# A change to a kernel

A Trainium2 kernel in raw Bass. Each change is traced through the code before it is run; then its result is given, and at the end why.

## The inputs

From the reference program:

~~~python
D_MODEL = 1024
BATCH = 1
SEQ = 128
DEPTH = 1
DEC_BATCH = 1
DEC_SEQ = 512
PAST_LEN = 128
GRID_W = 64
N_FOUR_GROUPS = 4
FOUR_GROUP = 128
FOUR_W = N_FOUR_GROUPS * FOUR_GROUP
N_HEADS = 4
HEAD_K = 128
HEAD_V = 128
HGRN_K_W = N_HEADS * HEAD_K
HGRN_V_W = N_HEADS * HEAD_V
D_FF = 2816
CHUNK = 32
N_MOD = 9
EPS = 1e-6
IN_COLS = FOUR_W + 3 * HGRN_K_W + 2 * HGRN_V_W + 2 * D_MODEL
kernel_name = "hybrid_fnet_hgrn2_macaron_diffusion_step"
_drawn_inputs = setup_inputs
def setup_inputs(seed: int = 0) -> dict:
    key = jax.random.key(seed)
    ks = jax.random.split(key, 17)
    n = jax.random.normal
    f32 = jnp.float32
    return {
        "x_prompt": n(ks[0], (BATCH, SEQ, D_MODEL), f32),
        "x_sample": n(ks[1], (DEC_BATCH, DEC_SEQ, D_MODEL), f32),
        "state_hgrn": 0.5 * n(ks[2], (DEC_BATCH, DEPTH, 2, N_HEADS, HEAD_K, HEAD_V), f32),
        "c": n(ks[3], (DEC_BATCH, D_MODEL), f32),
        "c_ctx": n(ks[4], (D_MODEL,), f32),
        "w_mod": 0.5 * D_MODEL ** -0.5 * n(ks[5], (DEPTH, D_MODEL, N_MOD * D_MODEL), f32),
        "b_mod": 0.01 * n(ks[6], (DEPTH, N_MOD * D_MODEL), f32),
        "norm_pre": 1.0 + 0.05 * n(ks[7], (DEPTH, 3, D_MODEL), f32),
        "norm_post": 1.0 + 0.05 * n(ks[8], (DEPTH, 3, D_MODEL), f32),
        "ffn_w_in": D_MODEL ** -0.5 * n(ks[9], (DEPTH, 2, D_MODEL, 2 * D_FF), f32),
        "ffn_w_out": D_FF ** -0.5 * n(ks[10], (DEPTH, 2, D_FF, D_MODEL), f32),
        "w_in": D_MODEL ** -0.5 * n(ks[11], (DEPTH, D_MODEL, IN_COLS), f32),
        "w_four": FOUR_W ** -0.5 * n(ks[12], (DEPTH, FOUR_W, D_MODEL), f32),
        "hgrn_gain": 1.0 + 0.05 * n(ks[13], (DEPTH, HGRN_V_W), f32),
        "w_hgrn": HGRN_V_W ** -0.5 * n(ks[14], (DEPTH, HGRN_V_W, D_MODEL), f32),
        "w_out": D_MODEL ** -0.5 * n(ks[15], (DEPTH, D_MODEL, D_MODEL), f32),
        "lb_logits": 0.5 * n(ks[16], (DEPTH + 1, 2, HGRN_K_W), f32),
    }
def setup_inputs(seed=0):
    import zlib
    import numpy as np
    out = dict(_drawn_inputs(seed))
    spreads = {}
    factors = {'state_hgrn': 8.0, 'norm_post': 3.451, 'hgrn_gain': 6.248}
    for name, (base, spread) in spreads.items():
        noise = np.random.default_rng([zlib.crc32(name.encode()), seed]).standard_normal(out[name].shape)
        drawn = base * np.exp(spread * noise) if base else spread * noise
        out[name] = __import__('jax').numpy.asarray(drawn.astype(out[name].dtype))
    for name, factor in factors.items():
        out[name] = (out[name] * factor).astype(out[name].dtype)
    return out
~~~

## The kernel

This version passes the check below. Parts that the changes do not touch are left out, as marked.

~~~python
import concourse.bass as bass
from concourse import mybir
P = 128
D = 1024
KT = D // P
CTX, LAT = 128, 512
T = CTX + LAT
HALF = T // 2
QT = T // 4
NCH = T // P
DFF = 2816
FT = DFF // P
NH = 4
NMOD = 9
EPS = 1e-6
TB = T * 4
WIDE = 512
W_IN_Q, W_IN_ZF, W_IN_ZB, W_IN_V, W_IN_G, W_IN_GA, W_IN_GB = 512, 1024, 1536, 2048, 2560, 3072, 4096
fp32 = mybir.dt.float32
fp32r = mybir.dt.float32r
u8 = mybir.dt.uint8
ACT = mybir.ActivationFunctionType
# ... lines 23 to 49 stand in the diff
MERGE += [("br", n) for n in range(EARLY_GATES)]
MERGE += [(kind, n) for n in range(EARLY_GATES, KT) for kind in ("ga", "gb", "br")]
MOD_EARLY = 4
MOD_LATE = NMOD * D // 512 - MOD_EARLY
MOD_LATE_FREE = MOD_LATE
KEYS = [(0, 0), (0, 1), (0, 2), (0, 3), (1, 0), (1, 2), (1, 3), (1, 4)]
HB = 33
NEAR = 5
NLAT = 8 * HB
NF = NLAT + CTX
def plan():
    base, buf, free, order, need, fresh = {}, [], [], [], [], []
    held, landed = {}, {}
    for name, count, ring, again in STAGES:
        base[name] = len(buf)
        for n in range(count):
            i = len(buf)
            s = ring[n % len(ring)]
            buf.append(s)
            if again:
                free.append(None)
                order.append(order[i - count])
                need.append(None)
            else:
                free.append(held.get(s, -1))
                if name in SEVENTHS:
                    order.append(None)
                else:
                    order.append(len(fresh))
                    fresh.append(i)
                two_loads = name[:2] in ("vu", "wo") or name[:3] == "out" or (name == "merge" and MERGE[n][0] == "br")
                landed[s] = landed.get(s, 0) + (32 if two_loads else 16)
                need.append(landed[s])
            held[s] = i
    base["end"] = len(buf)
    half = FT // 2
    for f in ("0", "1"):
        free[base[f"out{f}A"] + 3] = base[f"out{f}A"] - 1
        free[base[f"out{f}B"] + 1] = base[f"out{f}A"] + half + 5
        free[base[f"out{f}B"] + 2] = base[f"out{f}A"] + half + 9
    for n, k in ((0, 11), (2, 14), (4, 17), (6, 21), (7, 21)):
        free[base["vuA"] + n] = base["out0B"] + half + k // 2
# ... lines 92 to 101 stand in the diff
                       t_const, t_dft, t_mask, y_prompt, y_sample, new_state):
    BASE, BUF, FREE, ORDER, NEED, FRESH = plan()
    FIRST_LO = [(0, 0), (1, 0), (2, 0), (0, 1), (1, 1), (2, 1)]
    LO_DVE = [BASE["out0B"] + m for m in (3, 7, 10, 13, 17)]
    LO_DVE += [BASE["out1B"] + m for m in (3, 6, 9, 12, 15, 18, 20, 21)]
    top = [(nc.sbuf_base + 31) // 32 * 32]
    def place(name, shape, dtype, at=None):
        size = mybir.dt.size(dtype)
        for n in shape[1:]:
            size *= n
        if at is None:
            at = top[0]
            top[0] = (at + size + 31) // 32 * 32
        return nc.alloc_sbuf_tensor_at(name, shape, dtype, offset=at)
    XTOK = place("XTOK", [P, NCH, D], fp32)
    h_at = top[0]
    Hhi = place("Hhi", [P, KT, T], fp32r)
    Hlo = place("Hlo", [P, KT, T], fp32r)
    YB = place("YB", [P, KT, T], fp32, at=h_at)
    HL32 = place("HL32", [P, KT, T], fp32, at=h_at + KT * TB)
    mid_at = top[0]
    Mhi = place("Mhi", [P, FT, T], fp32r)
    Mlo = place("Mlo", [P, FT, T], fp32r)
    M32 = place("M32", [P, FT, T], fp32, at=mid_at)
    slab_at = [top[0] + 8192 * s for s in range(3)]
    top[0] += 3 * 8192
    TT = [place(f"TT{s}", [P, T], fp32) for s in (0, 1)]
    tt2_at = top[0]
    TT.append(place("TT2", [P, T], fp32))
    ident = place("ident", [P, P + 32], fp32)
    ones_d = place("ones_d", [P, 32], fp32)
    SEL = place("SEL", [P, 4, P], fp32)
    RQ = place("RQ", [P, QT], fp32)
    VA = place("VA", [P, 120], fp32)
    VB = place("VB", [P, 36], fp32)
    MV = place("MV", [P, NMOD * KT, 2], fp32)
    Avec = place("Avec", [P, 3, KT, 2], fp32)
    Gvec = place("Gvec", [P, 3, KT, 2], fp32)
    LB = place("LB", [P, 5, 8], fp32)
    ST = place("ST", [P, 8, NCH], fp32)
    spare = place("spare", [P, 4], fp32)
    near_mask = place("near_mask", [P, NEAR, 32], u8)
    GROW = place("GROW", [48, P], fp32)
    assert top[0] <= nc.sbuf_usable_end, (top[0], nc.sbuf_usable_end)
    def tile_at(n):
        return mid_at + n * TB
    def slab_buffer(name, at, row=P):
        step = KT * P * 4 if row == P else P * 4
        hi = place(f"{name}_hi", [P, KT, row], fp32r, at=at)
        lo = place(f"{name}_lo", [P, KT, row], fp32r, at=at + step)
        full = place(f"{name}_in", [P, KT, row], fp32, at=at + step)
        return hi[:, :, 0:P], lo[:, :, 0:P], full[:, :, 0:P]
    FIXED = [slab_buffer(f"W{s}", slab_at[s]) for s in range(3)]
    FIXED.append(slab_buffer("W3", h_at + KT * TB, T))
    FIXED += [slab_buffer(f"W{s}", tile_at(n), T) for s, n in ((4, FT + 4), (5, FT + 12))]
    KEPT = {
        "vuA": [slab_buffer(f"V{n}", tile_at(8) + 8192 * n) for n in range(5)],
        "woA": [slab_buffer(f"O{n}", at) for n, at in enumerate(
            (tile_at(20), tile_at(31), tile_at(31) + 8192, tile_at(24), tile_at(24) + 8192))],
        "in1A": [slab_buffer(f"I{n}", at) for n, at in enumerate(
# ... lines 162 to 167 stand in the diff
    RING = [(place(f"S_hi{n}", [P, KH, P], fp32r, at=ring_at + 4096 * n),
             place(f"S_lo{n}", [P, KH, P], fp32r, at=ring_at + 4096 * n + 2048),
             place(f"S_in{n}", [P, KH, P], fp32, at=ring_at + 4096 * n + 2048)) for n in range(4)]
    W = []
    for name, count, _, _ in STAGES:
        W += [FIXED[s] if s < 6 else EXTRA if s == 11 else SEVENTH if s == 12 else KEPT[name][s - 6] for s in BUF[len(W):len(W) + count]]
    JUNK = place("JUNK", [P, WIDE], fp32, at=tt2_at)
    DFTS = place("DFTS", [P, 512], fp32, at=tt2_at)
    XH = place("XH", [P, KT, T], fp32, at=tile_at(0))
    rowsA = place("rowsA", [120, P], fp32, at=tile_at(8))
    rowsB = place("rowsB", [36, P], fp32, at=tile_at(8) + 512)
    modrow = [place(f"modrow{r}", [P, 512], fp32, at=tile_at(8) + 1024 + 2048 * r) for r in range(2)]
    late_at = [tile_at(MOD_LATE_FREE), tile_at(FT + MOD_LATE_FREE)]
    early_at = late_at[0] + 16384 + 2 * 2048
    modw = [place(f"modw{s}", [P, KT, 512], fp32, at=at)
            for s, at in enumerate((h_at + KT * TB, early_at, early_at + 16384, early_at + 2 * 16384))]
    modl = [place(f"modl{s}", [P, KT, 512], fp32, at=late_at[s]) for s in (0, 1)]
    modrowl = place("modrowl", [P, 512], fp32, at=late_at[0] + 16384)
    S2 = place("S2", [P, KT, 62], fp32, at=late_at[0] + 16384 + 2048)
    VT = place("VT", [P, NCH, WIDE], fp32, at=tile_at(0))
    UT = place("UT", [P, NCH, WIDE], fp32, at=tile_at(4))
    QD = place("QD", [P, 2, 2, T], fp32, at=tile_at(8))
    KD = place("KD", [P, 2, 2, T], fp32, at=tile_at(12))
    FD = place("FD", [P, 2, 2, T], fp32, at=tile_at(16))
    GT = place("GT", [P, NH, T], fp32, at=tile_at(20))
    AT = place("AT", [P, T], fp32, at=tile_at(24))
    UM = place("UM", [P, 2, WIDE], fp32, at=tile_at(24))
    KX = [place(f"KX{n}", [P, T], fp32, at=tile_at(25 + n)) for n in range(2)]
    OSQ = place("OSQ", [P, T], fp32, at=tile_at(27))
    ATN = place("ATN", [P, NCH, 32], fp32, at=tile_at(27))
    KTOK = place("KTOK", [P, 8, P], fp32, at=tile_at(28))
# ... lines 199 to 244 left out
    def sem(name):
        if name not in sems:
            sems[name] = nc.alloc_semaphore(name)
        return sems[name]
# ... lines 249 to 252 left out
    OUT_A, OUT_B = ("out0A", "woA", "out1A"), ("out0B", "woB", "out1B")
# ... lines 254 to 265 left out
    def y_need(b, t, blk):
        grp = int(t > 2)
        if t in (2, 4):
            return slab_done, BASE[out_stage(b, grp)] + (blk + 1) * out_slabs(b)
# ... lines 270 to 276 left out
    def level_ap(tensor, hd, first, tokens, h):
        base = tensor[:, 0, hd % 2, first:first + tokens]
        return bass.AP(base.tensor, base.offset,
# ... lines 280 to 282 left out
    def ring_entries():
        s1, s2, s4, spare_one = 0, 1, 2, 3
        entries = []
        for _ in range(SEVEN):
# ... lines 287 to 293 left out
    def seven_slabs(f, p):
        i = BASE[SEVENTHS[f]] + 2 * p
# ... lines 296 to 303 left out
    def _(sp):
        sp.dma_start(XTOK[:, 0, :], x_prompt[0]).then_inc(sem("x_in0"), 16)
        for t in range(1, NCH):
            sp.dma_start(XTOK[:, t, :], x_sample[0, (t - 1) * P:t * P, :]).then_inc(sem(f"x_in{t}"), 16)
        wm = w_mod[0].rearrange("(k p) n -> p k n", p=P)
        def load_early_mod(i):
            n = MOD_ROUNDS[i // 2][i % 2]
            sp.dma_start(modw[i][:, :, :], wm[:, :, n * 512:(n + 1) * 512]).then_inc(sem(f"modw_in{i}"), 16)
        def load(i, k0, kn, src):
            if FREE[i] >= 0:
                sp.wait_ge(slab_done, FREE[i] + 1)
            sp.dma_start(W[i][2][:, k0:k0 + kn, :], src).then_inc(raw_full[BUF[i]], 16)
        def load_wide(i, w, k, first_col):
            if FREE[i] >= 0:
                sp.wait_ge(slab_done, FREE[i] + 1)
            s = BUF[i]
            for kk in range(2):
                sp.dma_start(W[i][2][:, 4 * kk:4 * kk + 4, :],
                             w[:, k + kk, first_col:first_col + WIDE].rearrange("p (b c) -> p b c", c=P))\
                    .then_inc(raw_full[s], 16)
        def load_mod(i):
            s = int(i == 1)
            sp.dma_start(modl[s][:, :, :], wm[:, :, (MOD_EARLY + i) * 512:(MOD_EARLY + i + 1) * 512])\
                .then_inc(sem(f"modl_in{s}"), 16)
        def load_pair(first, w, j):
            load(first, 0, KT, w[:, :, j * P:(j + 1) * P])
            load(first + 1, 0, KT, w[:, :, DFF + j * P:DFF + (j + 1) * P])
        def load_gains(b):
            sp.wait_ge(sem("g_out"), 16)
            sp.wait_ge(slab_done, BASE[OUT_A[b]] + (0 if b == 1 else 1))
            for cnd in range(2):
                src = bass.AP(g_rows.tensor, g_rows.offset + (16 * b + cnd) * P, [[0, P], [2 * P, KT], [1, P]])
                sp.dma_start(gains_of(cnd), src).then_inc(sem("g_in"), 16)
            if b == 0:
                sp.dma_start(YB[:, 0:7, tile_cols(4)], t_mask).then_inc(sem("mask_in"), 16)
        def load_out(b, grp, w):
            i = BASE[out_stage(b, grp)]
            n = out_slabs(b)
            for m in range(2 * n):
                if grp == 0 and m == (4 if b == 1 else 8):
                    load_gains(b)
                load_wide(i + m, w, 2 * (m % n), m // n * WIDE)
        w0 = ffn_w_in[0, 0].rearrange("(k p) n -> p k n", p=P)
        def load_in0(n):
            first_col = n // 2 * P + n % 2 * DFF
            load(n, 0, KT, w0[:, :, first_col:first_col + P])
        load_early_mod(0)
        load_early_mod(1)
        for n in range(3):
            load_in0(n)
        load_early_mod(2)
        load_early_mod(3)
        load_in0(3)
        load_mod(0)
        sp.wait_ge(sem("mod_mm"), MOD_EARLY)
        load_mod(1)
# ... lines 360 to 373 stand in the diff
        load_out(0, 0, wo0)
        load_out(0, 1, wo0)
        wi = w_in[0].rearrange("(k p) n -> p k n", p=P)
        for m in range(8):
            load_wide(BASE["vuA"] + m, wi, 2 * (m % 4), (W_IN_V, 0)[m // 4])
        sp.wait_ge(sem("y_ss"), y_seq(0, 4, 1) + 1)
        sp.dma_start(DFTS[:, :], t_dft[:, 0:512]).then_inc(sem("dft_in"), 16)
        sp.dma_start(DFTL[:, :, :], t_dft[:, 512:512 + 8 * 512].rearrange("p (a b) -> p a b", b=512))\
            .then_inc(sem("dft_in"), 16)
        for hd in range(NH):
            for m, first_col in enumerate((W_IN_Q, W_IN_ZF, W_IN_ZB, W_IN_G)):
                at = first_col + hd * P
                load(BASE["heads"] + 4 * hd + m, 0, KT, wi[:, :, at:at + P])
        w4 = w_four[0].rearrange("(k p) n -> p k n", p=P)
        wh = w_hgrn[0].rearrange("(k p) n -> p k n", p=P)
        for m, (kind, n) in enumerate(MERGE):
            i = BASE["merge"] + m
            cols = slice(n * P, (n + 1) * P)
            if kind == "br":
                load(i, 0, NH, w4[:, :, cols])
                load(i, NH, NH, wh[:, :, cols])
            else:
                at = n * P + (W_IN_GA if kind == "ga" else W_IN_GB)
                load(i, 0, KT, wi[:, :, at:at + P])
        wo = w_out[0].rearrange("(k p) n -> p k n", p=P)
        load_out(1, 0, wo)
        w1 = ffn_w_in[0, 1].rearrange("(k p) n -> p k n", p=P)
        for j in range(EARLY_PAIRS):
            load_pair(BASE["in1A"] + 2 * j, w1, j)
        for j in range(EARLY_PAIRS, FT):
            load_pair(BASE["in1s"] + 2 * (j - EARLY_PAIRS), w1, j)
        wo1 = ffn_w_out[0, 1].rearrange("(k p) n -> p k n", p=P)
        load_out(2, 0, wo1)
        load_out(2, 1, wo1)
        for t in range(NCH - 1):
            sp.wait_ge(sem("x_new"), 2 * NCH + t + 1)
            dst = y_prompt[0] if t == 0 else y_sample[0, (t - 1) * P:t * P, :]
            sp.dma_start(dst, XTOK[:, t, :]).then_inc(sem("y_out"), 16)
        for half in range(2):
            cols = slice(half * WIDE, half * WIDE + WIDE)
            sp.wait_ge(sem("x_last"), half + 1)
            sp.dma_start(y_sample[0, 3 * P:4 * P, cols], XTOK[:, 4, cols]).then_inc(sem("y_out"), 16)
        sp.wait_ge(sem("y_out"), 16 * (NCH + 1))
    @block.gpsimd
    def _(pool):
        def subtract(i, k0, k1):
            hi, lo, full = W[i]
            return nc.gpsimd.tensor_tensor(lo[:, k0:k1, :], full[:, k0:k1, :], hi[:, k0:k1, :].bitcast(fp32),
                                           ALU.subtract)
        for i, half in FIRST_LO:
            pool.wait_ge(hi_done, i + 1)
            if half == 0 and i:
                pool.wait_ge(sem("h0_ready"), (1, KT // 2)[i - 1])
            subtract(i, 4 * half, 4 * half + 4).then_inc(sem("first_lo"), 1)
        def low(hi, lo, full):
            return nc.gpsimd.tensor_tensor(lo, full, hi.bitcast(fp32), ALU.subtract)
        def token_lows(f):
            for n, x in enumerate((T2, T1, T4)):
                pool.wait_ge(sem("t_hi"), 3 * f + n + 1)
                low(*(y[:, :, :] for y in x)).then_inc(sem("t_lo"), 1)
        def seven_low(f, p):
            _, gate, value = seven_slabs(f, p)
            s1, _, s4 = S_AT[p]
            p += f * SEVEN
            pool.wait_ge(sem("s_made"), 4 * p + 3)
            pool.wait_ge(sem("seven_hi"), 7 * p + 1)
            low(*(x[:, 0:KH, :] for x in gate)).then_inc(sem("seven_lo"), 1)
            pool.wait_ge(sem("seven_hi"), 7 * p + 4)
            low(*(x[:, :, :] for x in s1)).then_inc(sem("seven_lo"), 1)
            pool.wait_ge(sem("seven_hi"), 7 * p + 5)
            low(*(x[:, 0:KH, :] for x in value)).then_inc(sem("seven_lo"), 1)
            pool.wait_ge(sem("seven_hi"), 7 * p + 6)
            low(*(x[:, KH:KT, :] for x in value)).then_inc(sem("seven_lo"), 1)
            pool.wait_ge(sem("seven_hi"), 7 * p + 7)
            low(*(x[:, :, :] for x in s4)).then_inc(sem("seven_lo"), 1)
        for n, i in enumerate(FRESH):
            if n < 3 or i in LO_DVE:
                continue
            if i in (6, BASE["out1A"]):
                token_lows(int(i != 6))
            if i in (BASE["out0A"], BASE["out1A"]):
                for p in range(SEVEN):
                    seven_low(int(i == BASE["out1A"]), p)
            step = 2 if BASE["heads"] <= i < BASE["merge"] + 2 * EARLY_GATES else 4
            pool.wait_ge(hi_done, n + 1)
            for k in range(0, KT, step):
                m = subtract(i, k, k + step)
            m.then_inc(lo_done, 1)
    @block.tensor
    def _(pe):
        mm = nc.tensor.matmul
        def passes(i, hi, lo):
            return enumerate(((W[i][0], hi), (W[i][0], lo), (W[i][1], hi)))
        def slab_ready(i):
            n = ORDER[i]
            if FRESH[n] in LO_DVE:
                pe.wait_ge(sem("lo_dve"), LO_DVE.index(FRESH[n]) + 1)
            else:
                pe.wait_ge(lo_done, n + 1 - 3 - sum(1 for i in LO_DVE if i < FRESH[n]))
        def slab(i, outs, x, spans, k_of=range(KT), lead=True, tail=True):
            for n, k in enumerate(k_of):
                hi, lo = x[n]
                for a, (w, src) in passes(i, hi, lo):
                    for out, (c0, c1) in zip(outs, spans):
                        m = mm(out[:, 0:c1 - c0], w[:, k, :], src[:, c0:c1],
                               start=lead and n == 0 and a == 0, stop=tail and n == len(x) - 1 and a == 2)
            return m
        SPAN2 = ((0, HALF), (HALF, T))
        def both(n):
            return PP[n][:, 0, :], PP[n][:, 1, :]
        h_tiles = [(Hhi[:, k, :], Hlo[:, k, :]) for k in range(KT)]
        def wide(i, hi, lo, k, tiles, bank_of, lead, tail, done=None, used_up=True):
            slab_ready(i)
            for t in tiles:
# ... lines 488 to 516 left out
        def mod_slab(w, i, first=False):
# ... lines 518 to 521 left out
            m.then_inc(sem("mod_mm"), 1)
# ... lines 523 to 567 left out
        def out_group(b, grp, hi, lo, ready):
            i = BASE[out_stage(b, grp)]
# ... lines 570 to 581 left out
        def last_slabs():
            n = out_slabs(2)
            for t in GROUP[1]:
                for m in range(2 * n - LAST, 2 * n):
                    wide(BASE["out1B"] + m, Mlo, Mhi, 2 * (m % n), (t,), lambda t: y_bank(2, t, 1), False,
                         m == 2 * n - 1, "y_done" if t == 3 else None, t == 4)
        def mixer_out():
            i, n = BASE["woA"], KT // 2
# ... lines 590 to 602 left out
            i = BASE["woB"]
# ... lines 604 to 612 left out
        def out_banks_free(b, grp, blk):
            if b != 1:
                n = (b // 2 + 1) * SEVEN
# ... lines 616 to 649 left out
        def seven_products(f, p):
# ... lines 651 to 654 left out
            p += f * SEVEN
            back = p - f
            pe.wait_ge(sem("seven_lo"), 5 * p + 1)
            if second and f:
                pe.wait_ge(sem("hid_ready"), 3 * EARLY_PAIRS)
# ... lines 660 to 663 left out
            if first:
                pe.wait_ge(sem("t_lo"), 3 * f + 1)
                pe.wait_ge(sem("hid_ready"), (1 + f) * EARLY_PAIRS)
# ... lines 667 to 711 left out
        def late_mods(n):
            if n in MOD_AFTER:
                late_mod(MOD_AFTER.index(n))
# ... lines 715 to 725 left out
        for j in range(1, EARLY_PAIRS):
# ... lines 727 to 740 left out
        last_mod = MOD_LATE - len(MOD_AFTER) - 1
        for p in range(SEVEN):
            seven_products(0, p)
            if p <= last_mod:
                late_mod(len(MOD_AFTER) + p)
# ... lines 746 to 753 left out
        for grp, stage in enumerate(("vuA", "vuB")):
            for m in range(8):
# ... lines 756 to 765 left out
                wide(BASE[stage] + m, Hhi, Hlo, k, GROUP[grp], lambda t: at + t, m % 4 == 0, m % 4 == 3)
                if grp == 0 and m in (3, 5):
                    to_features(0, {3: 3, 5: 4}[m])
        heads = BASE["heads"]
# ... lines 770 to 905 left out
        merge = BASE["merge"]
# ... lines 907 to 953 left out
        for j in range(EARLY_PAIRS):
# ... lines 955 to 957 left out
            for u in range(2):
                i = BASE["in1A"] + 2 * j + u
# ... lines 960 to 963 left out
                elif j > 1:
                    pe.wait_ge(sem("hid_ready" if u else "gate_ready"), EARLY_PAIRS + j - 1)
# ... lines 966 to 969 left out
        for j in range(EARLY_PAIRS):
            for u in range(2):
                i = BASE["in1B"] + 2 * j + u
                slab_ready(i)
                if j > 1:
                    pe.wait_ge(sem("hid_ready" if u else "gate_ready"), 2 * EARLY_PAIRS + j - 1)
                slab(i, (bank(early_bank(1, j, u)),), h_tiles, (G_COLS[1],)).then_inc(slab_done, 1)
        for p in range(SEVEN):
# ... lines 978 to 982 left out
    def _(act):
# ... lines 984 to 1027 left out
        def mod_rows(slabs, rows):
            act.wait_ge(sem("mod_mm"), slabs)
# ... lines 1030 to 1041 left out
        mod_rows(MOD_EARLY, modrow[1])
# ... lines 1043 to 1076 left out
        def out_group(b, grp):
            i = BASE[out_stage(b, grp)]
# ... lines 1079 to 1081 left out
            for m in range(2 * n if (b, grp) != (2, 1) else 2 * n - LAST):
# ... lines 1083 to 1086 left out
                if b != 1 and grp == 0:
                    for j in range(EARLY_PAIRS + 2 * m + 2, min(FT, EARLY_PAIRS + 2 * m + 4)):
# ... lines 1089 to 1097 left out
        def whole_high(f, j):
            if j < EARLY_PAIRS:
                act.wait_ge(sem("hid_ready"), (1 + 2 * f) * EARLY_PAIRS)
                act.wait_ge(sem("product"), 5 * (f + 1) * SEVEN - 3)
            else:
                act.wait_ge(sem("product"), 5 * (f + 1) * SEVEN)
                act.wait_ge(sem("hid_a"), f * SEVEN + j - EARLY_PAIRS + 1)
                act.wait_ge(sem("hid_b"), f * SEVEN + j - EARLY_PAIRS + 1)
# ... lines 1106 to 1118 left out
        def mixer_boundary():
            i = BASE["woA"]
# ... lines 1121 to 1142 left out
            i = BASE["woB"]
# ... lines 1144 to 1169 left out
        def late_rows(p):
            last_mod = MOD_LATE - len(MOD_AFTER) - 1
            if p == last_mod + 1:
                mod_rows(MOD_EARLY + MOD_LATE, modrowl)
# ... lines 1174 to 1183 left out
        def value_highs(f, p):
            i, _, value = seven_slabs(f, p)
            s1, s2, s4 = S_AT[p]
            p += f * SEVEN
# ... lines 1188 to 1200 left out
        def second_gate(f, p):
            act.wait_ge(sem("c12_done"), f * SEVEN + p + 1)
            A(seven_banks(f, p)[2], A_C12, ACT.Silu).then_inc(sem("gate_b"), 1)
        def seven_gates(f):
            act.wait_ge(slab_done, BASE[SEVENTHS[f]])
            A(T3[0], T3_IN[f][:, :, :], ACT.Copy).then_inc(sem("t3_hi"), 1)
            for p in range(SEVEN):
                i, _, _ = seven_slabs(f, p)
                x = seven_banks(f, p)[0]
                n = f * SEVEN + p
                if p:
                    second_gate(f, p - 1)
                    act.wait_ge(sem("u3_done"), n)
                else:
                    act.wait_ge(sem("hid_ready"), (1 + 2 * f) * EARLY_PAIRS)
                act.wait_ge(sem("product"), 5 * n + 1)
                A(A_P1, x, ACT.Copy).then_inc(sem("p1_copied"), 1)
                if p + 1 < SEVEN:
                    gate_highs(f, p + 1)
                    value_highs(f, p + 1)
                else:
                    for j in range(EARLY_PAIRS):
                        whole_high(f, j)
                if f == 0:
                    late_rows(p)
                act.wait_ge(slab_done, i + 1)
                A(x, x, ACT.Silu).then_inc(sem("gate_a"), 1)
                if p + 2 >= SEVEN:
                    after_slab(i)
                    after_slab(i + 1)
            second_gate(f, SEVEN - 1)
            for j in range(EARLY_PAIRS, EARLY_PAIRS + 2):
                whole_high(f, j)
        for j in range(EARLY_PAIRS):
            after_slab(2 * j)
            gate_out(j, (two(TT[0][:, :]), halves(2 if j == 1 else 0)))
            if j == 1:
# ... lines 1238 to 1244 stand in the diff
        act.wait_ge(sem("g_out"), 16)
        out_group(0, 0)
        out_group(0, 1)
        for grp, stage in enumerate(("vuA", "vuB")):
            for m in range(8):
                after_slab(BASE[stage] + m)
                if grp == 0:
                    second_steps(0, m)
                if m % 4 == 3:
                    blk = m // 4
                    at = (0, 3)[blk] if grp == 0 else (0, 2)[blk] - 3
                    for t in GROUP[grp]:
                        A((VT, UT)[blk][:, t, :], bank(at + t), ACT.Copy).then_inc(sem("vu_out"), 1)
        heads = BASE["heads"]
        def evac_slab(h, m):
            i = heads + 4 * h + m
            act.wait_ge(slab_done, i + 1)
            if m == 1:
                if h:
                    act.wait_ge(sem("tt1_free"), h)
            elif 3 * h + (m + 1) // 2:
                act.wait_ge(sem("tt0_free"), 3 * h + (m + 1) // 2)
            A(two(TT[m % 2 if m < 3 else 0][:, :]), halves(m % 2 if m < 3 else 0), ACT.Sigmoid)\
                .then_inc(sem("t_ready"), 1)
            after_slab(i)
        def level_keys(hd, lev):
            if lev == 1:
                act.wait_ge(sem("ks_ready"), hd + 1)
                if hd:
                    act.wait_ge(sem("lev_mm"), 8 * hd)
            else:
# ... lines 1276 to 1345 left out
        merge = BASE["merge"]
# ... lines 1347 to 1372 left out
            gate_sigmoid(m, n, pr)
        for g in range(NH):
            y_high(g)
        token_keys(last)
        context_states(last)
        gate_sigmoid(3, 1, 1)
        output_square(last)
        output_std(last)
        for hd in range(NH - 1):
            o_high(hd)
        gate_sigmoid(4, 2, 0)
        o_high(last)
        gate_sigmoid(5, 2, 1)
        for m, (kind, n) in enumerate(MERGE):
            if m < 2 * EARLY_GATES:
                continue
            if kind == "br":
                after_slab(merge + m)
                merged_hi(n)
            else:
                gate_sigmoid(m, n, int(kind == "gb"))
        mixer_boundary()
        for stage, grp in (("in1A", 0), ("in1B", 1)):
            c0, c1 = G_COLS[grp]
            for j in range(EARLY_PAIRS):
                n = (1 + grp) * EARLY_PAIRS + j
                after_slab(BASE[stage] + 2 * j)
                gate_out(n, (TT[0][:, c0:c1], bank(early_bank(grp, j, 0))[:, 0:c1 - c0]))
                if (grp, j) == (0, 0):
                    h_high_half(1, 4)
                    h_hi(1, 4)
                if (grp, j) == (1, 0):
# ... lines 1405 to 1411 stand in the diff
        out_group(2, 1)
    @block.vector
    def _(dve):
        V = nc.vector
        chain = [0]
        def link(ins):
            chain[0] += 1
            ins.then_inc(sem("dve_chain"), 1)
            dve.wait_ge(sem("dve_chain"), chain[0])
        V.memset(S2[:, :, :], 0.0).then_inc(sem("s2_zero"), 1)
        V.memset(ones_d[:, :], 1.0 / D).then_inc(sem("ones_set"), 1)
        link(V.memset(SEL[:, :, :], 0.0))
        for q in range(4):
            m = V.memset(SEL[32 * q:32 * q + 32, q, :], 1.0 / 32)
        m.then_inc(sem("ones_set"), 1)
        dve.wait_ge(sem("vec_evac"), 2)
        link(V.tensor_tensor(LB[:, 0, :], VB[:, 4:12], VB[:, 12:20], ALU.max))
        link(V.tensor_tensor(LB[:, 1, :], VB[:, 4:12], LB[:, 0, :], ALU.subtract))
        V.tensor_tensor(LB[:, 2, :], VB[:, 12:20], LB[:, 0, :], ALU.subtract).then_inc(sem("lb_max"), 1)
        dve.wait_ge(sem("x0_sd"), 1)
        V.reciprocal(ST[:, 7, :], ST[:, 6, :]).then_inc(sem("x0_r"), 1)
        for t in range(NCH):
            dve.wait_ge(sem("x0_T"), t + 1)
            V.tensor_copy(XH[:, :, tile_cols(t)], quads(flat(t % 3))).then_inc(sem("x0_feat"), 1)
        def mod_vectors(block_at, slabs):
            t0, step = 4 * slabs[0], 4 * (slabs[1] - slabs[0])
            span = slice(t0, 4 * slabs[-1] + 4)
            def groups(ap):
                return bass.AP(ap.tensor, ap.offset, [ap.ap[0], [step * ap.ap[1][0], len(slabs)], [ap.ap[1][0], 4]])
            for cnd in range(2):
                sums = PP[3][:, 1, block_at:block_at + P].rearrange("p (q i c) -> p i q c", q=4, c=2)
                link(V.tensor_tensor(groups(MV[:, span, cnd]), sums[:, 0:len(slabs), :, cnd], groups(VA[:, span]),
# ... lines 1444 to 1516 left out
        def slab_low(stage, m):
            i = BASE[stage] + m
# ... lines 1519 to 1577 left out
        def token_combinations(f):
            if f:
                dve.wait_ge(sem("h_lo"), 2 * NCH)
                dve.wait_ge(sem("h_hi"), 2 * NCH)
            else:
                dve.wait_ge(sem("h0_ready"), KT)
            t3, bsum = T3_IN[f], BSUM[f]
            whole(0, 0, bsum)
            link(whole(0, HALF, t3))
            V.tensor_tensor(T1[2][:, :, :], t3[:, :, :], bsum[:, :, :], ALU.subtract).then_inc(sem("t_made"), 1)
            dve.wait_ge(sem("t_made"), 4 * f + 1)
            link(whole(KH, HALF, bsum))
            V.tensor_tensor(T2[2][:, :, :], bsum[:, :, :], T1[2][:, :, :], ALU.subtract).then_inc(sem("t_made"), 1)
            V.tensor_tensor(t3[:, :, :], bsum[:, :, :], t3[:, :, :], ALU.subtract).then_inc(sem("t_made"), 1)
            dve.wait_ge(sem("t_made"), 4 * f + 3)
            link(whole(KH, 0, bsum))
            V.tensor_tensor(T4[2][:, :, :], T2[2][:, :, :], bsum[:, :, :], ALU.subtract).then_inc(sem("t_made"), 1)
        def first_sums(f, p):
# ... lines 1596 to 1598 left out
            p += f * SEVEN
# ... lines 1600 to 1608 left out
        def last_sum(f, p):
            i, gate, _ = seven_slabs(f, p)
            _, s2, s4 = S_AT[p]
            p += f * SEVEN
# ... lines 1613 to 1617 left out
        def lows(f, p):
            _, gate, _ = seven_slabs(f, p)
            s2 = S_AT[p][1]
            p += f * SEVEN
            dve.wait_ge(sem("s_made"), 4 * p + 4)
            dve.wait_ge(sem("seven_hi"), 7 * p + 3)
            V.tensor_tensor(s2[1][:, :, :], s2[2][:, :, :], s2[0][:, :, :].bitcast(fp32), ALU.subtract)\
                .then_inc(sem("seven_lo_dve"), 1)
            hi, lo, full = (y[:, KH:KT, :] for y in gate)
            V.tensor_tensor(lo, full, hi.bitcast(fp32), ALU.subtract).then_inc(sem("seven_lo_dve"), 1)
        def c12(f, p):
            z, n = seven_banks(f, p)[2], f * SEVEN + p
# ... lines 1630 to 1634 left out
        def hidden_b(f, p):
            z, n = seven_banks(f, p)[2], f * SEVEN + p
            dve.wait_ge(sem("gate_b"), n + 1)
            dve.wait_ge(sem("c22_done"), n + 1)
            V.tensor_tensor(M32[:, EARLY_PAIRS + p, HALF:T], z, A_C22, ALU.mult).then_inc(sem("hid_b"), 1)
# ... lines 1640 to 1643 left out
        def late_vectors():
            dve.wait_ge(sem("mod_fold"), 3)
            mod_vectors(2 * P, range(MOD_EARLY, MOD_EARLY + MOD_LATE))
# ... lines 1647 to 1650 left out
        def seven_sums(f):
            dve.wait_ge(sem("t3_hi"), f + 1)
            V.tensor_tensor(T3[1], T3_IN[f][:, :, :], T3[0].bitcast(fp32), ALU.subtract).then_inc(sem("t3_lo"), 1)
            for p in range(SEVEN):
                i, _, _ = seven_slabs(f, p)
                x, y, z, v = seven_banks(f, p)
                n = f * SEVEN + p
# ... lines 1658 to 1666 left out
                if p + 1 < SEVEN:
# ... lines 1668 to 1671 left out
                dve.wait_ge(sem("product"), 5 * n + 4)
                if n:
                    dve.wait_ge(sem("c21_done"), n)
                V.tensor_tensor(A_U3, A_P1, y, ALU.add).then_inc(sem("u3_done"), 1)
                dve.wait_ge(sem("u3_done"), n + 1)
                if n:
                    dve.wait_ge(sem("hid_b"), n)
                V.tensor_tensor(A_C22, A_U3, z, ALU.add).then_inc(sem("c22_done"), 1)
                if p + 1 < SEVEN:
                    lows(f, p + 1)
                else:
                    whole_low(f, 1)
                    whole_low(f, 2)
                dve.wait_ge(slab_done, i + 2)
                if n:
                    dve.wait_ge(sem("hid_a"), n)
                V.tensor_tensor(A_C21, A_U3, v, ALU.subtract).then_inc(sem("c21_done"), 1)
                dve.wait_ge(sem("gate_a"), n + 1)
                dve.wait_ge(sem("c21_done"), n + 1)
                V.tensor_tensor(M32[:, EARLY_PAIRS + p, 0:HALF], x, A_C21, ALU.mult).then_inc(sem("hid_a"), 1)
                if f == 0 and p == MOD_LATE - len(MOD_AFTER) + 1:
                    late_vectors()
            for j in range(3, EARLY_PAIRS):
                whole_low(f, j)
            c12(f, SEVEN - 1)
            hidden_b(f, SEVEN - 1)
            for j in range(EARLY_PAIRS, FT):
                whole_low(f, j)
        for j in range(EARLY_PAIRS):
            dve.wait_ge(slab_done, 2 * j + 2)
            dve.wait_ge(sem("gate_ready"), j + 1)
# ... lines 1703 to 1709 stand in the diff
        seven_sums(0)
        dve.wait_ge(sem("mask_in"), 16)
        for q in range(4):
            part = slice(32 * q, 32 * q + 32)
            m = V.tensor_copy(near_mask[part, :, :], YB[part, 0:NEAR, 4 * P + 32 * q:4 * P + 32 * q + 32])
        link(m)
        first_group(0)
        x_scale(0, 3)
        x_scale(0, 4)
        h_affine(0, 3)
        h_low(0, 3)
        h_affine(0, 4)
        h_low(0, 4)
        def mix_tiles():
            dve.wait_ge(sem("vu_out"), 10)
            for a in range(2):
                V.tensor_tensor(UM[:, a, :], UT[:, 1 + a, :], UT[:, 3 + a, :], ALU.add)
                m = V.tensor_tensor(UT[:, 3 + a, :], UT[:, 1 + a, :], UT[:, 3 + a, :], ALU.subtract)
            link(m)
            V.tensor_tensor(UT[:, 1, :], UM[:, 0, :], UM[:, 1, :], ALU.add)
            V.tensor_tensor(UT[:, 2, :], UM[:, 0, :], UM[:, 1, :], ALU.subtract).then_inc(sem("u_mixed"), 1)
        mix_tiles()
        def blocks(tensor, hd, array, h, side):
            return tensor[:, array, hd % 2, :].rearrange("p (b c) -> p b c", c=2 * h)[:, :, side * h:(side + 1) * h]
        def totals(hd, array, h, side):
            ap = blocks(FD, hd, array, h, side)[:, :, 0:1]
            return ap.to_broadcast([P, T // (2 * h), h]) if h > 1 else ap
        def gated(h, m, dst):
            dve.wait_ge(sem("t_ready"), 4 * h + m + 1)
            if m == 0 and h >= 2:
                dve.wait_ge(sem("o_mm"), h - 1)
# ... lines 1741 to 1893 left out
        for m, (kind, n) in enumerate(MERGE):
# ... lines 1895 to 1897 left out
            dve.wait_ge(slab_done, BASE["merge"] + m + 1)
# ... lines 1899 to 1906 left out
                dve.wait_ge(sem("mg_done"), n)
            V.tensor_tensor(TT[2][:, :], a[:, :], b[:, :], ALU.add).then_inc(sem("mg_ready"), 1)
            dve.wait_ge(sem("mg_hi"), n + 1)
            V.tensor_tensor(MGlo[:, n, :], TT[2][:, :], MGhi[:, n, :].bitcast(fp32), ALU.subtract)\
                .then_inc(sem("mg_done"), 1)
        for t in GROUP[0]:
            y_gain(1, t, 0)
        for t in range(NCH):
            if t > 2:
                y_gain(1, t, 0)
            if t == 4:
                h_affine(1, 3)
                h_low(1, 3)
            y_gain(1, t, 1)
            y_sum(1, t)
            x_add(1, t)
            if t == 3:
                h_affine(1, 2)
            x_scale(1, t)
            if t in (1, 2):
                h_affine(1, t - 1)
            if t in (1, 2, 3):
                h_low(1, t - 1)
        def early_hidden(grp, j):
            c0, c1 = G_COLS[grp]
            dve.wait_ge(slab_done, BASE[("in1A", "in1B")[grp]] + 2 * j + 2)
            n = (1 + grp) * EARLY_PAIRS + j
            dve.wait_ge(sem("gate_ready"), n + 1)
            V.tensor_tensor(M32[:, j, c0:c1], TT[0][:, c0:c1], bank(early_bank(grp, j, 1))[:, 0:c1 - c0], ALU.mult)\
                .then_inc(sem("hid_ready"), 1)
        early_hidden(0, 0)
# ... lines 1938 to 1953 stand in the diff
_INS = ["x_prompt", "x_sample", "state_hgrn", "c", "c_ctx", "w_mod", "b_mod", "norm_pre", "norm_post", "ffn_w_in",
        "ffn_w_out", "w_in", "w_four", "hgrn_gain", "w_hgrn", "w_out", "lb_logits"]
_OUTS = [(1, 128, 1024), (1, 512, 1024), (1, 1, 2, 4, 128, 128)]
def _tables():
    import numpy as np
    n = np.arange(P)
    const = np.zeros((P, P + 32), np.float32)
    const[n, n] = 1.0
    const[n, P + n % 32] = 1.0
    turn = 2 * np.pi * (np.outer(n, n) % P) / P
    t = np.arange(LAT)
    row, col = t // 64, t % 64
    turn_lat = 2 * np.pi * ((8 * (row[:, None] * row[None, :] % 8) + col[:, None] * col[None, :] % 64) % 64) / 64
    lat = [f(turn_lat).reshape(4, P, LAT).transpose(1, 0, 2).reshape(P, 4 * LAT) / 256 for f in (np.cos, np.sin)]
    dft = np.concatenate([np.cos(turn), -np.sin(turn), np.cos(turn) / P, np.sin(turn) / P] + lat, axis=1)
    x = n[:, None] ^ n[None, :]
    mask = np.stack([(x >> k) == 1 for k in range(7)], axis=1)
    return {"t_const": const, "t_dft": dft.astype(np.float32), "t_mask": mask.astype(np.float32)}
def kernel(**inputs):
    import numpy as _np
    import concourse.bacc as _bacc
    from concourse import mybir as _mybir
    from concourse.bass_utils import run_bass_kernel_spmd as _run
    nc = _bacc.Bacc("TRN2", target_bir_lowering=False, num_devices=1)
    arrays, args = {}, []
    feed = [(name, _np.ascontiguousarray(inputs[name])) for name in _INS] + list(_tables().items())
    for name, a in feed:
        arrays[f"in_{name}"] = a
        args.append(nc.dram_tensor(f"in_{name}", a.shape, _mybir.dt.from_np(a.dtype), kind="ExternalInput").ap())
    for i, shape in enumerate(_OUTS):
        args.append(nc.dram_tensor(f"out_{i}", shape, _mybir.dt.float32, kind="ExternalOutput").ap())
    hybrid_step_kernel(nc, *args)
    r = _run(nc, [arrays], core_ids=[0])
    return tuple(r.results[0][f"out_{i}"] for i in range(len(_OUTS)))
~~~

## The check

Each version is built for the chip and then run in the instruction-level simulator with its race detector on. The run must end, and the outputs must be finite and agree with the reference within bounds. A version can fail by a data race, a semaphore race, a deadlock, NaN or inf, wrong values, a read of memory that it has not written, or a refusal by the build. The simulator fills memory that was never written with NaN and refuses most reads of bytes that still belong to an earlier tile. The race detector takes semaphore waits and drains, with what follows from them, as order. Queue order serves between TensorE's matmuls and transposes, except in the row-tile case below; on another engine it does not order a compute instruction's write after an earlier compute instruction's read, whatever the distance. It also counts as data races, when nothing orders them, two engines on one PSUM bank and 32-partition quadrant, reads included; two matmuls from different row tiles of one tiling mode into one bank and quadrant; and two Pool instructions in which different Q7 cores both read or both write the same 16 partitions, the cores being counted from each operand's start partition. A wait on an engine's compute instruction covers its earlier compute instructions. Most reads of SBUF or PSUM bytes last written under another tensor's name are refused, padding included.

## Change 1, to the kernel above

~~~diff
--- before.py
+++ after.py
@@ -23,27 +23,27 @@
 ALU = mybir.AluOpType
 GROUP = ((0, 1, 2), (3, 4))
 G_COLS = ((0, 384), (384, 640))
-EARLY_PAIRS = 4
+EARLY_PAIRS = 3
 SEVEN = FT - EARLY_PAIRS
 KH = KT // 2
 SEVENTHS = ("in0s", "in1s")
 KEEP = [6, 7, 8, 9, 10]
 STAGES = [
-    ("in0", 2 * EARLY_PAIRS, [0, 1, 2, 11, 0, 1, 2, 0], False),
-    ("in0s", 2 * SEVEN, [12, 1, 2, 0], False),
+    ("in0", 2 * EARLY_PAIRS, [0, 1, 2, 11, 0, 1], False),
+    ("in0s", 2 * SEVEN, [12, 2, 0, 1], False),
     ("out0A", FT, [1, 2, 0, 3], False), ("out0B", FT, [0, 4, 5, 1, 2], False),
     ("vuA", 8, [6, 1, 7, 2, 8, 0, 9, 10], False), ("vuB", 8, [6, 1, 7, 2, 8, 0, 9, 10], True),
     ("heads", 4 * NH, [1, 2, 0], False),
     ("merge", 3 * KT, [2, 0, 1], False),
     ("woA", KT, KEEP[:3] + [2, 0, 1] + KEEP[3:], False),
     ("woB", KT, KEEP[:3] + [2, 0, 1] + KEEP[3:], True),
-    ("in1A", 2 * EARLY_PAIRS, KEEP[:2] + [2, 0, 1] + KEEP[2:], False),
-    ("in1B", 2 * EARLY_PAIRS, KEEP[:2] + [2, 0, 1] + KEEP[2:], True),
-    ("in1s", 2 * SEVEN, [12, 2, 0, 1], False),
+    ("in1A", 2 * EARLY_PAIRS, KEEP[:2] + [2, 0, 1] + KEEP[2:3], False),
+    ("in1B", 2 * EARLY_PAIRS, KEEP[:2] + [2, 0, 1] + KEEP[2:3], True),
+    ("in1s", 2 * SEVEN, [12, 9] + [2, 0, 1, 12] * SEVEN, False),
     ("out1A", FT, [2, 0, 1, 3], False), ("out1B", FT, [1, 4, 5, 2, 0], False),
 ]
 MOD_ROUNDS = ((0, 2), (1, 3))
-MOD_AFTER = [2, 3, 5, 7]
+MOD_AFTER = [2, 3, 5]
 EARLY_GATES = 3
 LAST = 3
 MERGE = [(kind, n) for n in range(EARLY_GATES) for kind in ("ga", "gb")]
@@ -92,10 +92,11 @@
     branch = base["merge"] + MERGE.index(("br", 3))
     for n, after in ((0, branch), (1, branch), (2, branch), (6, base["woA"] - 1), (7, base["woA"] - 1)):
         free[base["woA"] + n] = after
-    for n, after in ((0, base["woA"]), (1, base["woA"] + 1)) + tuple((n, base["in1A"] - 1) for n in (5, 6, 7)):
+    for n, after in ((0, base["woA"]), (1, base["woA"] + 1)) + ((5, base["in1A"] - 1),):
         free[base["in1A"] + n] = after
-    free[base["in0s"]] = 4
+    free[base["in0s"]] = 3
     free[base["in1s"]] = base["in1A"] - 1
+    free[base["in1s"] + 1] = base["in1A"] - 1
     return base, buf, free, order, need, fresh
 def hybrid_step_kernel(nc, x_prompt, x_sample, state_hgrn, c, c_ctx, w_mod, b_mod, norm_pre, norm_post,
                        ffn_w_in, ffn_w_out, w_in, w_four, hgrn_gain, w_hgrn, w_out, lb_logits,
@@ -162,6 +163,7 @@
             (tile_at(16), tile_at(38), tile_at(4), tile_at(4) + 8192, tile_at(4) + 2 * 8192))],
     }
     EXTRA = slab_buffer("W11", tile_at(14) - 8192)
+    KEPT["in1s"] = KEPT["in1A"]
     KEPT.update({"vuB": KEPT["vuA"], "woB": KEPT["woA"], "in1B": KEPT["in1A"]})
     SEVENTH = slab_buffer("W12", tile_at(34))
     ring_at = tile_at(34) + 8192
@@ -360,14 +362,17 @@
         def next_mod(i):
             sp.wait_ge(sem("mod_mm"), MOD_EARLY + (1 if i == 2 else i))
             load_mod(i)
-        for n in (4, 5, 6):
+        for n in (4, 5):
             load_in0(n)
         next_mod(2)
-        load_in0(7)
-        for p in range(SEVEN):
+        j = EARLY_PAIRS
+        load(BASE["in0s"] + 1, 0, KT, w0[:, :, DFF + j * P:DFF + (j + 1) * P])
+        sp.wait_ge(sem("mod_mm"), MOD_EARLY + 2)
+        load(BASE["in0s"], 0, KT, w0[:, :, j * P:(j + 1) * P])
+        next_mod(3)
+        for p in range(1, SEVEN):
             j = EARLY_PAIRS + p
-            load(BASE["in0s"] + 2 * p, 0, KT, w0[:, :, j * P:(j + 1) * P])
-            load(BASE["in0s"] + 2 * p + 1, 0, KT, w0[:, :, DFF + j * P:DFF + (j + 1) * P])
+            load_pair(BASE["in0s"] + 2 * p, w0, j)
             if 3 + p < MOD_LATE:
                 next_mod(3 + p)
         wo0 = ffn_w_out[0, 0].rearrange("(k p) n -> p k n", p=P)
@@ -1238,7 +1243,6 @@
                 token_highs(0)
             if j == 2:
                 gate_highs(0, 0)
-            if j == 3:
                 value_highs(0, 0)
             after_slab(2 * j + 1)
         seven_gates(0)
@@ -1405,7 +1409,6 @@
                     token_highs(1)
                 if (grp, j) == (1, 1):
                     gate_highs(1, 0)
-                if (grp, j) == (1, 2):
                     value_highs(1, 0)
         seven_gates(1)
         out_group(2, 0)
@@ -1703,7 +1706,7 @@
             V.tensor_tensor(two(M32[:, j, :]), two(TT[0][:, :]), halves(1), ALU.mult).then_inc(sem("hid_ready"), 1)
             if j == 0:
                 token_combinations(0)
-            if j == 2:
+            if j == 1:
                 first_sums(0, 0)
                 last_sum(0, 0)
                 lows(0, 0)
@@ -1938,16 +1941,14 @@
         h_affine(1, 4)
         h_low(1, 4)
         early_hidden(0, 1)
+        token_combinations(1)
         early_hidden(0, 2)
-        token_combinations(1)
-        early_hidden(0, 3)
         early_hidden(1, 0)
-        early_hidden(1, 1)
         first_sums(1, 0)
         last_sum(1, 0)
+        early_hidden(1, 1)
+        lows(1, 0)
         early_hidden(1, 2)
-        lows(1, 0)
-        early_hidden(1, 3)
         seven_sums(1)
         first_group(2)
     block_cm.__exit__(None, None, None)
~~~

### Trace

1. Hunks in order.
 - Constants: `EARLY_PAIRS` 4 to 3, so `SEVEN` = 22 - 3 = 19. The rings of in0, in0s, in1A, in1B and in1s change, and `MOD_AFTER` loses 7.
 - `plan()`: `FREE` of in1A entries 5 to 7 shrinks to entry 5; `free[in0s]` 4 to 3; `free[in1s + 1]` added.
 - `KEPT["in1s"] = KEPT["in1A"]`: slot 9 gets a buffer for in1s.
 - SP: the in0 loads stop at slab 5. in0s+1 is loaded before in0s, with a `mod_mm` wait of 6 between them. `next_mod(3)` moves out of the loop, which now starts at p = 1.
 - ACT: `value_highs(0, 0)` moves to j == 2, and `value_highs(1, 0)` to (1, 1).
 - DVE: the f = 0 first sums move to j == 1. At f = 1 `token_combinations(1)`, `first_sums`, `last_sum` and `lows` are reordered among three early pairs.

2. Stage bases. in0 has 6 entries, indices 0 to 5. `BASE["in0s"]` = 6 with 38 entries (6 to 43), and `BASE["out0A"]` = 44. Before the change in0 had 8 entries (0 to 7), in0s began at 8 with 36 entries, and out0A was also 44.

3. Slots of in0: 0, 1, 2, 11, 0, 1. Held at the end: slot 0 by entry 4, slot 1 by entry 5, slot 2 by entry 2. In0s entry 1 (slot 2) has FREE 2, entry 2 (slot 0) FREE 4, entry 3 (slot 1) FREE 5. A middle trip, p = 9, uses entries 18 and 19, slots 0 and 1. The last, p = 18, uses entries 36 and 37, slots 12 and 2. Each pair waits for the pair two before it, so the rotation closes.

4. Does the gate slab in slot 12 land on a live modulation slab? `SEVENTH` starts at `tile_at(34)` and covers 8192 bytes, tiles 34 to 37.2. `modl[1]` is at `tile_at(FT+14)`, tile 36 onward for 16384 bytes. They overlap. `free[base["in0s"]] = 3` alone waits for slab 3 and not for the late mod after it. `sp.wait_ge(sem("mod_mm"), MOD_EARLY + 2)` demands the early four and late mods 0 and 1, and late mod 1 is the one in `modl[1]`. That line closes it.

5. Late mods. `MOD_LATE` = 18 - 4 = 14. SP loads 0, 1, 2, 3, then 3 + p for p = 1 to 10, that is 4 to 13. PE consumes three by `MOD_AFTER`; its loop has `last_mod` = 14 - 3 - 1 = 10 and takes 3 to 13. The fourteen agree. `next_mod(3)` waits `mod_mm` >= 7, which is late mods 0 to 2 done, and `late_mod(2)` comes after slab 5, which needs nothing from in0s. No cycle.

6. in1s: entries 0 and 1 are slots 12 and 9, then 2, 0, 1, 12 repeated; entries 36 and 37 are slots 1 and 12. Slot 9 is `KEPT["in1s"][3]`, at `tile_at(4) + 8192`, tiles 7.2 to 10.4. Can a hidden tile overwrite it while in use? `M32[:, EARLY_PAIRS + p, ...]` reaches tile 7 at p = 4, and pair 0 is the only user. Writing p = 4's hidden tile needs p = 4's products, later on PE than those of p = 0. Its earlier owner is covered by `free[base["in1s"] + 1] = base["in1A"] - 1`, the bound entry 6 of in1A had. Slots 2, 0 and 1 are held by the in1B entries, so their first in1s loads wait for those.

7. Moved work on DVE at f = 0: after `hid_ready` of j = 1 it runs `first_sums(0, 0)`, which reads the raw pair. The raw pair needs slab_done >= 4 and `mod_mm` >= 6. Both come from PE work up to slab 3 and late mod 1, which do not need DVE's j = 2. The waits inside `first_sums` are left out; no cycle shows in printed lines.

8. Pool walks `for n, i in enumerate(FRESH)`. Which indices are in `FRESH`? In `plan()`, `if name in SEVENTHS: order.append(None)`, and only the `else` branch does `fresh.append(i)`. So in0s contributes none. FRESH begins 0, 1, 2, 3, 4, 5, 44, 45 and so on. n = 3, 4, 5 give the lows of slabs 3, 4, 5, and n = 6 gives i = 44.

9. The unchanged Pool line is `if i in (6, BASE["out1A"]): token_lows(int(i != 6))`. With four early pairs index 6 was the seventh slab of in0, a fresh one. Now 6 is `BASE["in0s"]`, absent from FRESH. Does `token_lows(0)` get called any other way? The Pool block is printed whole; its only call is that line. At i = 44 Pool goes straight to `seven_low(0, 0)`, and the next match is i = `BASE["out1A"]`, with f = 1.

10. Who waits? PE in `seven_products(0, p)` has `if first: pe.wait_ge(sem("t_lo"), 3 * f + 1)`, a wait for 1 at f = 0. The only printed increments of `t_lo` are in `token_lows`, on Pool. `first` is set in a line left out, but the token lows of T2, T1 and T4 are operands of the f = 0 products and the branch waits for them.

11. Can Pool reach out1A without PE? It must pass `seven_low(0, p)` for 19 values of p, each waiting on `s_made` 4p + 3, and then the `hi_done` of the out0A slabs. The p = 3 gate uses slot 0, whose load waits for slab_done of in0s entry 2, a pair 1 slab from the stuck PE. SP stops there, DVE's sums stop for lack of raw slabs, and Pool stops in `seven_low`. DVE also waits for `product`, and ACT for `product` 5n + 1. The cycle is PE on `t_lo`, Pool on `s_made`, DVE and SP on PE.

12. Could another fault be met earlier? The missing lows are never read, since PE stops before them, so no unwritten read arises. The early overlap in step 4 is ordered. `lo_done` counts stay right: slab 3 needs 1, slab 5 needs 3, and Pool gives them. Space does not grow, since the slot 9 views reuse existing bytes. The Trainium skill's page "Debugging Trainium Hangs" names an unsatisfiable semaphore wait as a usual cause of a hang, which is what step 11 shows.

13. Ranking: the lost `token_lows(0)` is certain on every schedule and comes in the first seven-product phase. The re-ringed slots and moved sums are consistent where printed. The run is forecast to stop with PE waiting for `t_lo` >= 1 and the other engines waiting behind it.

Verdict before the run: it deadlocks (chance of passing: 3 in 100).

### Result

The version deadlocked.

~~~text
DeadlockException: Deadlock detected!
simulate(): machine quiescent with 13 timeline(s) still parked — deadlock:
  Core 0: PE waits for PL, PL waits for DVE, DVE waits for PE.
  Core 0: PE is stuck at I-2345 (EventSemaphore, just before kernel.py:646): t_lo (Sem142) is 0 and must be >= 1. PL I-1456 (TensorTensor, kernel.py:434) would add 1, but comes 354 instructions after I-911, where PL is stuck; 2 more instructions would add to it.
  Core 0: PL is stuck at I-911 (EventSemaphore, just before kernel.py:434): s_made (Sem138) is 4 and must be >= 7. DVE I-13713 (TensorTensor, kernel.py:1606) would add 1, but comes 2 instructions after I-13710, where DVE is stuck; 147 more instructions would
~~~

## Trying a fix

Steps 9 and 10 found this: index 6 is absent from FRESH, so token_lows(0) never runs. The message's PE wait, t_lo at 0 against 1, matches. The call must precede seven_low(0, 0) and follow the low of slab 5; out0A, already f = 1's pattern, supplies that.

~~~diff
--- before.py
+++ after.py
@@ -455,6 +455,6 @@
             if n < 3 or i in LO_DVE:
                 continue
-            if i in (6, BASE["out1A"]):
-                token_lows(int(i != 6))
+            if i in (BASE["out0A"], BASE["out1A"]):
+                token_lows(int(i == BASE["out1A"]))
             if i in (BASE["out0A"], BASE["out1A"]):
                 for p in range(SEVEN):
~~~

FRESH holds 44 directly after 5, so Pool makes the three token lows after slab 5 and before the first gate low, the place they had before index 6. Their t_hi waits depend on ACT at j == 1, before the sevens, so no new cycle appears. No space changes. The remaining risk is a fault hidden until now: slot 9 in in1s, the reordered second-layer sums, or a hard-coded count in a left-out line. The printed counts agree, so a pass is the likelier end. Chance of passing: 77 in 100.

The patched version passed the check.

The run confirms the moved call in the simulator; the patched version was not run on a chip. It cures the fault and keeps the whole change. "The call must precede seven_low(0, 0) and follow the low of slab 5" is too strict: Pool passed pair 0 without it, so a call before `seven_low(0, 1)` also precedes the stuck wait. The forecast's "no new cycle" leaned on the left-out body of `token_highs`.

## Why change 1 failed

A `wait_ge` that is not yet met can end only if an increment for it is issued on a path that does not itself need the waiter to get past that wait. Here the increments hang on a match against FRESH, which `plan()` fills only from stages outside `SEVENTHS` and not marked as repeats. Before the change index 6 was an in0 slab, which protected the line. A chip would hang too (not run): no reachable instruction raises the semaphore.

The trace in hindsight. The forecast was right. Steps 8 to 10 decided it and hold. Step 11 is false in two places. "SP stops there", at the p = 3 gate: likely SP stops earlier, at `next_mod(4)` after pair 1's loads, since that needs `mod_mm` 8 and `late_mod(3)` follows the blocked `seven_products(0, 0)`. "DVE's sums stop for lack of raw slabs": pair 1's loads need slab_done 5 and 6 and, ahead of them on SP, `mod_mm` 7, all already reached, and the message has DVE waiting for PE. The cycle itself stands. Steps 7 and 10 leaned on left-out lines (the waits in `first_sums`, the setting of `first`). The first result settles that PE meets the `t_lo` wait; the pass of the patched version settles the doubts on slots and moved sums for the simulator.

To carry over. When a stage-size constant changes, look for literal numbers that are matched against the members of a derived list (here the slab number `6` in a walk over FRESH), and check that each is still a member and still stands for the intended point, above all where the match triggers a semaphore's increments.
